# A change to a kernel

A Trainium2 kernel in Tile. Each change is traced through the code before it is run; then its result is given, and at the end why.

## The inputs

From the reference program:

~~~python
D_MODEL = 1024
BATCH = 1
SEQ = 512
DEPTH = 1
N_META = 16
D_MIX = D_MODEL
HEAD_DIM = 64
D_ATTN = D_MIX // 2
N_ATTN_HEADS = D_ATTN // HEAD_DIM
D_CONV = D_MIX - D_ATTN
N_CONV_GROUPS = D_CONV // HEAD_DIM
CONV_WIDTH = 3
D_FF = 4 * D_MODEL
Q_BLOCK = 128
EPS = 1e-5
NEG_INF = -1e30
D_IN_PROJ = 3 * D_ATTN + N_ATTN_HEADS + 3 * D_CONV
DEPTH_2 = 2
N_A_LAYERS = DEPTH_2 // 2
N_B_LAYERS = DEPTH_2 - N_A_LAYERS
PLE_DIM = 256
SSM_DIM = D_MODEL
SSM_GROUP_DIM = 16
SSM_GROUPS = SSM_DIM // SSM_GROUP_DIM
SSM_STATE = 64
SSM_CHUNK = 128
N_HEADS = 8
REL_BUCKETS = 32
REL_MAX_EXACT = REL_BUCKETS // 2
REL_MAX_DIST = 128
D_FF_2 = 2816
NEG_INF_2 = -1e30
EPS_2 = 1e-6
_drawn_inputs = setup_inputs
def setup_inputs(seed=0):
    out = dict(first_inputs(seed))
    for name, value in second_inputs(seed + 1).items():
        if name != "x":
            out[name + "_2"] = value
    return out
def setup_inputs(seed=0):
    import zlib
    import numpy as np
    out = dict(_drawn_inputs(seed))
    spreads = {}
    factors = {'out_norm_g': 3.296,
     'norm_mlp_g': 3.592,
     'ssm_norm_2': 5.74,
     'ssm_lambda_re_2': 64.0,
     'k_norm_2': 5.32,
     'attn_norm_2': 4.479,
     'q_norm_2': 3.967,
     'lambda_q1_2': 3.354,
     'lambda_k1_2': 6.48,
     'lambda_k2_2': 7.095,
     'ffn_conv_b_2': 2.773,
     'ple_norm_2': 5.587,
     'subln_2': 3.409}
    for name, (base, spread) in spreads.items():
        noise = np.random.default_rng([zlib.crc32(name.encode()), seed]).standard_normal(out[name].shape)
        drawn = base * np.exp(spread * noise) if base else spread * noise
        out[name] = __import__('jax').numpy.asarray(drawn.astype(out[name].dtype))
    for name, factor in factors.items():
        out[name] = (out[name] * factor).astype(out[name].dtype)
    return out
~~~

## The kernel

This version passes the check below. Parts that the changes do not touch are left out, as marked.

~~~python
import math
from contextlib import ExitStack, contextmanager
import numpy as np
import concourse.bass as bass
import concourse.tile as tile
from concourse import mybir
from concourse._compat import with_exitstack
F32 = mybir.dt.float32
FR = mybir.dt.float32r
I32 = mybir.dt.int32
AF = mybir.ActivationFunctionType
ALU = mybir.AluOpType
AX = mybir.AxisListType
P = 128
T = 512
TM = 528
D = 1024
# ... lines 18 to 21 left out
EPS2 = 1e-6
# ... lines 23 to 28 left out
def tm_chunks(key, kt0, kt1, c0, nc=512):
    out = []
    k = kt0
    if (kt1 - kt0) % 2:
        out.append((key, k, 1, c0, nc))
        k += 1
    while k < kt1:
        out.append((key, k, 2, c0, nc))
        k += 2
    return out
def weight_plan():
    c = []
    w = ("w_in", 0)
    c.append((w, 0, 8, 1536, 8))
    for m in range(4):
        c.append((w, 0, 8, 512 + 128 * m, 128))
        c.append((w, 0, 8, 128 * m, 128))
    c += tm_chunks(w, 0, 8, 1024)
    for m in range(4):
        for base in (2056, 2568, 1544):
            c.append((w, 0, 8, base + 128 * m, 128))
    for n in range(2):
        for k in YORDER[::2]:
            c.append((("w_out", 0), k, 2, 512 * n, 512))
    for q in range(4):
        for m in range(8):
            c.append((("w_ff1", 0), 0, 8, 128 * (8 * q + m), 128))
        for n in range(2):
            c += tm_chunks(("w_ff2", 0), 8 * q, 8 * q + 8, 512 * n)
    for s in range(4):
        c.append((("ssm_w_in_2", 0), 0, 4, 256 * s, 256))
        c.append((("ssm_w_in_2", 0), 4, 4, 256 * s, 256))
# ... lines 61 to 63 left out
    for l in range(2):
# ... lines 65 to 71 left out
        for a, b in PARTS:
            for i in range(a, b):
                c.append((("ffn_w_up_2", l), 0, 8, 2816 + 128 * i, 128))
                c.append((("ffn_w_up_2", l), 0, 8, 128 * i, 128))
# ... lines 76 to 82 left out
class Stream:
    def __init__(self, nc, raw, spl, wap, ahead, nraw):
# ... lines 85 to 88 left out
        for _, _, n, _, w in self.plan:
            self.off.append(self.off[-1] + P * n * w)
# ... lines 91 to 93 left out
    def skip_to(self, key):
        i = next(i for i, c in enumerate(self.plan) if c[0] == key)
# ... lines 96 to 106 left out
    def _split(self):
        j = self.n_split
        n = self.plan[j][2] * self.plan[j][4]
        while self.n_dma <= j:
# ... lines 111 to 113 left out
        if self.hi_on_act:
            self.nc.scalar.copy(t[:, 0, :n], r[:, :n])
# ... lines 116 to 120 left out
        while self.n_dma < min(j + 1 + self.nraw, len(self.plan)):
# ... lines 122 to 125 left out
    def fill(self, most=100):
        while most and self.n_split < min(self.n_done + self.ahead, len(self.plan)):
            self._split()
            most -= 1
    def get(self):
        j = self.n_get
        self.n_get += 1
        if j not in self.splt:
            self.fill()
        t = self.splt.pop(j)
        _, _, k, _, w = self.plan[j]
        return Chunk(t, k, w)
    def release(self, n=1):
        self.n_done += n
        self.fill()
class Chunk:
    def __init__(self, t, k, w):
        self.k, self.w = k, w
        self.hi = t[:, 0, :k * w].rearrange("p (k w) -> p k w", w=w)
        self.lo = t[:, 1, :k * w].rearrange("p (k w) -> p k w", w=w)
GAINS = {}
def _gains():
    o = 0
    for nm, n in (
        [(g, 8) for g in ("mix", "out", "mlp", "ssm", "ffn0", "ple0", "kv", "attn", "ffn1", "ple1")]
# ... lines 151 to 154 left out
    ):
        GAINS[nm] = (o, n)
# ... lines 157 to 169 left out
def pack(inp):
# ... lines 171 to 173 left out
    for (name, l), k0, nk, c0, w in weight_plan():
        a = f[name] if l is None else f[name][l]
        a = a[k0 * P:(k0 + nk) * P, c0:c0 + w].reshape(nk, P, w).transpose(1, 0, 2)
        parts.append(a.reshape(-1))
# ... lines 178 to 186 left out
    def put(nm, a):
        o, n = GAINS[nm]
# ... lines 189 to 209 left out
    out["pt"] = np.ascontiguousarray(f["p_2"][:, 0].transpose(0, 2, 1).reshape(2, 2, P, T).transpose(0, 2, 1, 3))
# ... lines 211 to 214 left out
    cr, ci = f["ssm_c_re_2"][0], f["ssm_c_im_2"][0]
    brn, bin_ = br.transpose(1, 0, 2), bi.transpose(1, 0, 2)
    crn, cin = cr.transpose(2, 0, 1), ci.transpose(2, 0, 1)
# ... lines 218 to 236 left out
class Kern:
    def __init__(self, ctx, tc, A, out, raw_bufs=3, spl_bufs=6):
        self.ctx, self.tc, self.nc, self.A, self.out = ctx, tc, tc.nc, A, out
        nc = self.nc
        pool = lambda name, bufs, **kw: ctx.enter_context(tc.tile_pool(name=name, bufs=bufs, **kw))
        self.const = pool("const", 1)
        self.misc = pool("misc", 1)
# ... lines 244 to 248 left out
        self.S = Stream(nc, self.rawp, self.splp, A["w"], spl_bufs, raw_bufs)
# ... lines 250 to 252 left out
    def mark(self, label):
        if MARKS is not None:
            MARKS.append((label, int(self.nc.get_next_instruction_name()[2:])))
    def G(self, dt=F32, name="g"):
        return self.gp.tile([P, GRAN], dt, tag="g", name=name)
    def bank(self):
        return self.psp.tile([P, 512], F32, tag="ps", name="ps")
    def consts(self):
# ... lines 261 to 268 left out
        self.ident = self.cst[:, 0:P]
# ... lines 270 to 272 left out
    def gain(self, nm, i=0):
        o, n = GAINS[nm]
# ... lines 275 to 281 left out
    def copy(self, out, in_, eng=None):
        if eng is None:
            self.flip ^= 1
            eng = "act" if self.flip else "dve"
        if eng == "act":
            self.nc.scalar.copy(out, in_)
        else:
            self.nc.vector.tensor_copy(out, in_)
    def rsqrt(self, out, in_):
        self.nc.gpsimd.tensor_tensor(out, in_, self.mhalf[:in_.shape[0], :in_.shape[1]], ALU.pow)
    def mm3(self, ps, lh, ll, rh, rl, start, stop):
        mm = self.nc.tensor.matmul
        mm(ps, lh, rh, start=start, stop=False)
        mm(ps, lh, rl, start=False, stop=False)
        mm(ps, ll, rh, start=False, stop=stop)
    def split(self, hi, lo, src, gain=None):
        nc = self.nc
        if gain is None:
            nc.scalar.copy(hi, src)
            nc.vector.tensor_tensor(lo, src, hi.bitcast(F32), ALU.subtract)
        else:
            nc.scalar.activation(hi, src, AF.Identity, scale=gain)
            nc.vector.scalar_tensor_tensor(lo, src, gain, hi.bitcast(F32), ALU.mult, ALU.subtract)
# ... lines 305 to 309 left out
    def background(self, n=1):
        while n and self.bg:
# ... lines 312 to 316 left out
    def acts(self, n=8):
        hi = self.G(FR, "ahi")[:, :n * T].rearrange("p (k t) -> p k t", t=T)
        lo = self.G(FR, "alo")[:, :n * T].rearrange("p (k t) -> p k t", t=T)
        return hi, lo
    def fm(self, act, c, ps, a, b):
        hi, lo = act
        n = c.k
        for k in range(n):
            self.mm3(ps, c.hi[:, k, :], c.lo[:, k, :], hi[:, k, a:b], lo[:, k, a:b], k == 0, k == n - 1)
    def fm_first(self, act, handlers):
        cs = [self.S.get() for _ in handlers]
        ps = [self.bank() for _ in handlers]
        for i, (c, p) in enumerate(zip(cs, ps)):
            self.fm(act, c, p[:, 0:256], 0, 256)
            if i == 0:
                self.run_deferred(1)
        self.run_deferred()
        for c, p, f in zip(cs, ps, handlers):
            self.fm(act, c, p[:, 256:512], 256, 512)
            self.S.release()
            f(p)
    def tm(self, act, nch, on_tt, tt_outer=False, after_chunk=None, hold=False):
        hi, lo = act
        S = self.S
        if not tt_outer:
            acc = [None] * 4
            k0 = 0
            for ci in range(nch):
                c = S.get()
                for tt in range(4):
                    if ci == 0:
                        acc[tt] = self.bank()
                    s = slice(tt * P, tt * P + P)
                    for k in range(c.k):
                        self.mm3(acc[tt], hi[:, k0 + k, s], lo[:, k0 + k, s], c.hi[:, k, :], c.lo[:, k, :],
                                 ci == 0 and k == 0, ci == nch - 1 and k == c.k - 1)
                    if ci == nch - 1:
                        on_tt(tt, acc[tt])
                k0 += c.k
                S.release()
                if after_chunk:
                    after_chunk()
        else:
            cs = [S.get() for _ in range(nch)]
            for tt in range(4):
                acc = self.bank()
                s = slice(tt * P, tt * P + P)
                k0 = 0
                for ci, c in enumerate(cs):
                    for k in range(c.k):
                        self.mm3(acc, hi[:, k0 + k, s], lo[:, k0 + k, s], c.hi[:, k, :], c.lo[:, k, :],
                                 ci == 0 and k == 0, ci == nch - 1 and k == c.k - 1)
                    k0 += c.k
                    if tt == 3:
                        S.release()
# ... lines 372 to 377 stand in the diff
class Norm:
    def __init__(self, K, dests, eps, perm=False):
        self.K, self.dests, self.eps, self.perm = K, dests, eps, perm
        self.ss0 = K.misc.tile([P, 4], F32, tag="ss0", name="ss0", bufs=3)
        self.ss = K.misc.tile([P, 4], F32, tag="ss", name="ss", bufs=3)
        self.r = K.misc.tile([P, 4], F32, tag="r", name="r", bufs=3)
    def half(self, tt, n):
        K, nc = self.K, self.K.nc
        junk = K.misc.tile([P, 512], F32, tag="junk", name="junk")
        c = slice(tt, tt + 1)
        t = self.ss0 if n == 0 else self.ss
        nc.scalar.activation(junk, K.h[:, tt, n * 512:n * 512 + 512], AF.Square, accum_out=t[:, c])
        if n == 0:
            nc.vector.tensor_scalar(t[:, c], t[:, c], 1.0 / D, self.eps, ALU.mult, ALU.add)
        else:
            nc.vector.scalar_tensor_tensor(t[:, c], t[:, c], 1.0 / D, self.ss0[:, c], ALU.mult, ALU.add)
            K.rsqrt(self.r[:, c], t[:, c])
    def scale(self, tt):
        K, nc = self.K, self.K.nc
        xs = K.misc.tile([P, D], F32, tag="xs", name="xs", bufs=2)
        nc.vector.tensor_scalar(xs, K.h[:, tt, :], self.r[:, tt:tt + 1], None, ALU.mult)
        K.defer.append(lambda: self.transpose(tt, xs))
    def transpose(self, tt, xs):
        K, nc = self.K, self.K.nc
        for b in range(2):
            ps = K.bank()
            for q in range(4):
                kt = 4 * b + q
                nc.tensor.transpose(ps[:, q * P:q * P + P], xs[:, kt * P:kt * P + P], K.ident)
            for q in range(4):
                kt = 4 * b + q
                src = ps[:, q * P:q * P + P]
                for g, dst in self.dests:
                    if g is None:
                        if q == 3:
                            nc.scalar.copy(dst[:, 4 * b:4 * b + 4, tt * P:tt * P + P],
                                           ps.rearrange("p (k t) -> p k t", t=P))
                        continue
                    hi, lo = dst
                    if not self.perm:
                        s = slice(tt * P, tt * P + P)
                        K.split(hi[:, kt, s], lo[:, kt, s], src, K.gain(g, kt))
                    else:
                        sv = src.rearrange("p (j b s) -> p s b j", b=4, s=2)
                        j0 = 16 * (tt % 2)
                        hv, lv = (t[:, kt, :].rearrange("p (s h b j) -> p s h b j", s=2, h=2, b=4)
                                  [:, :, tt // 2, :, j0:j0 + 16] for t in (hi, lo))
                        nc.scalar.activation(hv, sv, AF.Identity, scale=K.gain(g, kt))
                        for s in range(2):
                            nc.vector.scalar_tensor_tensor(lv[:, s], sv[:, s], K.gain(g, kt),
                                                           hv[:, s].bitcast(F32), ALU.mult, ALU.subtract)
def block1_mixer(K):
    nc, A, S = K.nc, K.A, K.S
    ctx = ExitStack()
    pool = ctx.enter_context(K.tc.tile_pool(name="b1", bufs=1))
# ... lines 433 to 440 left out
    xtok = K.G(name="xtok")[:, :4 * D].rearrange("p (a d) -> p a d", d=D)
    mtok = K.G(name="mtok")[0:16, :D]
# ... lines 443 to 463 left out
    nc.vector.tensor_scalar(ss, ss, 1.0 / D, EPS1, ALU.mult, ALU.add)
# ... lines 465 to 469 left out
    def bcast_r():
        pb, pm = K.bank(), K.bank()
        sh = [P, 4, P]
        nc.vector.tensor_tensor(dg, K.ident.unsqueeze(1).to_broadcast(sh), rs[:, 0:4].unsqueeze(2).to_broadcast(sh), ALU.mult)
        dm = tg[0:16, 2560:2576]
        nc.vector.tensor_scalar(dm, K.ident[0:16, 0:16], rs[0:16, 4:5], None, ALU.mult)
        nc.tensor.matmul(pb, K.ones, dg.rearrange("p a t -> p (a t)"), start=True, stop=True)
        nc.tensor.matmul(pm[:, 0:16], K.ones[0:16, :], dm, start=True, stop=True)
        nc.scalar.copy(rbc[:, 16:], pb)
        nc.scalar.copy(rbc[:, 0:16], pm[:, 0:16])
        nc.vector.tensor_tensor(r2, rbc, rbc, ALU.mult)
    HV = ((0, 264), (264, 528))
    def fm_meta(c, m=P):
        ps = [K.bank(), K.bank()]
        for k in range(KT):
            for p, (a, b) in zip(ps, HV):
                K.mm3(p[:m, :264], c.hi[:, k, :], c.lo[:, k, :], xhi[:, k, a:b], xlo[:, k, a:b], k == 0, k == KT - 1)
        return ps
    cf = S.get()
    fps = fm_meta(cf, 8)
    S.release()
# ... lines 491 to 508 left out
    def gates2():
        pb = K.bank()
        for qb in range(4):
            nc.tensor.transpose(pb[:, qb * 8:qb * 8 + 8], cum[:, 16 + qb * P:16 + qb * P + P], K.ident[0:8, 0:8])
        nc.scalar.copy(cq.rearrange("p a h -> p (a h)"), pb[:, 0:32])
    for m in range(4):
        c = S.get()
        kps = fm_meta(c)
        S.release()
        c = S.get()
        qps = K.bank()
        K.fm(xact, c, qps, 16, TM)
        S.release()
# ... lines 522 to 537 left out
    ptm = K.misc.tile([P, D], F32, tag="xs", name="ptm", bufs=2)[0:16, 0:512]
    ckp = ctx.enter_context(K.tc.tile_pool(name="b1c", bufs=2))
    yhi, ylo = K.acts()
# ... lines 541 to 549 left out
    def stage_a(h):
# ... lines 551 to 553 left out
        m, r = h // 2, slice(64 * (h % 2), 64 * (h % 2) + 64)
        base = 1344 * (h % 2)
        nm = ckp.tile([P, 4], F32, tag="nm", name="nm")
        l = ckp.tile([P, 4], F32, tag="l", name="l")
        for qb in range(4):
# ... lines 559 to 561 left out
            pa = K.bank()
# ... lines 563 to 565 left out
            else:
                pb = K.bank()
# ... lines 568 to 573 left out
            nc.vector.tensor_reduce(nm[:, qb:qb + 1], s, AX.X, ALU.min)
            nc.scalar.activation(s, s, AF.Exp, bias=nm[:, qb:qb + 1], scale=-1.0, accum_out=l[:, qb:qb + 1])
        ls[h] = l
    ytok = {}
    def stage_t(h):
        base = 1344 * (h % 2)
        for qbs, eng in (((0, 1), "dve"), ((2,), "act"), ((3,), "dve")):
            pt = K.bank()
            o0 = PTO[qbs[0]]
            for qb in qbs:
                s = tg[:, base + OFF[qb]:]
                for i in range(qb + 1):
                    o = PTO[qb] - o0 + i * P
                    nc.tensor.transpose(pt[:, o:o + P], s[:, 16 + i * P:16 + i * P + P], K.ident)
            n = PTO[qbs[-1]] + P * (qbs[-1] + 1) - o0
            K.copy(PTS[:, o0:o0 + n], pt[:, :n], eng)
        pm = K.bank()
        for qb in range(4):
            s = tg[:, base + OFF[qb]:]
            nc.tensor.transpose(pm[0:16, qb * P:qb * P + P], s[:, 0:16], K.ident)
        K.copy(ptm, pm[0:16, :], "act")
    def stage_b(h):
        o = K.bank()
        hs = slice(h * 64, h * 64 + 64)
        for qb in range(4):
            oq = o[:, qb * 64:qb * 64 + 64]
            nc.tensor.matmul(oq, ptm[:, qb * P:qb * P + P], vm[:, hs], start=True, stop=False)
            for i in range(qb + 1):
                t = PTO[qb] + i * P
                nc.tensor.matmul(oq, PTS[:, t:t + P], v[:, i, hs], start=False, stop=i == qb)
# ... lines 604 to 607 left out
        sq = K.misc.tile([P, 512], F32, tag="junk", name="junk")[:, 0:256].rearrange("p (a e) -> p a e", e=64)
# ... lines 609 to 619 left out
    def stage_c(m):
        y = ytok.pop(m)
        pt = K.bank()
        for a in range(4):
            nc.tensor.transpose(pt[:, a * P:a * P + P], y[:, a, :], K.ident)
        K.split(yhi[:, YORDER.index(m), :], ylo[:, YORDER.index(m), :], pt, K.gain("out", m))
# ... lines 626 to 628 left out
    def conv_step(i):
        m, w = divmod(i, 3)
        c = S.get()
# ... lines 632 to 635 left out
        elif w == 1:
# ... lines 637 to 644 left out
        else:
            ps = K.bank()
# ... lines 647 to 649 left out
        S.release()
    def conv_norm(m):
        ps = K.bank()
        nc.tensor.matmul(ps, K.blk, t_sq, start=True, stop=True)
# ... lines 654 to 659 left out
    def on_v(tt, ps):
        nc.scalar.activation(v[:, tt, :], ps, AF.Identity, scale=rs[:, tt:tt + 1])
    mps = K.bank()
    acc = [K.bank() for _ in range(4)]
    for ci in range(4):
        c = S.get()
        for tt in range(4):
            s = slice(16 + tt * P, 16 + tt * P + P)
            for k in range(2):
                kk = 2 * ci + k
                K.mm3(acc[tt], xhi[:, kk, s], xlo[:, kk, s], c.hi[:, k, :], c.lo[:, k, :], kk == 0, kk == 7)
            if ci == 3:
                on_v(tt, acc[tt])
        for k in range(2):
            kk = 2 * ci + k
            K.mm3(mps[0:16, :], xhi[:, kk, 0:16], xlo[:, kk, 0:16], c.hi[:, k, :], c.lo[:, k, :], kk == 0, kk == 7)
        S.release()
    nc.scalar.activation(vm, mps[0:16, :], AF.Identity, scale=rs[0:16, 4:5])
    ci = 0
    pend_c = None
    for h in range(8):
        stage_t(h)
        if h < 7:
            stage_a(h + 1)
        for _ in range(2 if h % 2 == 0 else 1):
            conv_step(ci)
            ci += 1
        stage_b(h)
        if ci % 3 == 0:
            conv_norm(ci // 3 - 1)
        if pend_c is not None:
            stage_c(pend_c)
# ... lines 692 to 695 left out
    K.h = K.G(name="h")[:, :4 * D].rearrange("p (a d) -> p a d", d=D)
    nc.sync.dma_start(K.h, A["xtok"].rearrange("(a p) d -> p a d", p=P))
    order = K.acts()
    nm = Norm(K, [("mlp", order)], EPS1)
    def on0(tt, ps):
        K.add_h(tt, 0, ps)
        nm.half(tt, 0)
    def on1(tt, ps):
        K.add_h(tt, 1, ps)
        nm.half(tt, 1)
        nm.scale(tt)
    K.defer.append(lambda: stage_c(pend_c))
    n_chunk = iter(range(4))
    K.tm((yhi, ylo), 4, on0, after_chunk=lambda: next(n_chunk) == 1 and K.run_deferred())
    K.tm((yhi, ylo), 4, on1, tt_outer=True, hold=True)
    ctx.close()
    return order
def block1_ffn(K, act):
    nc, S = K.nc, K.S
    ctx = ExitStack()
    pool = ctx.enter_context(K.tc.tile_pool(name="ff", bufs=2))
    nxt = None
    K.bg = s5_prepare(K, pool)
    for q in range(4):
        K.mark('ff%d' % q)
        ahi, alo = K.acts()
        def relu2(m):
            def f(ps):
                r = pool.tile([P, T], F32, tag="r", name="r")
                nc.scalar.activation(r, ps, AF.Relu)
                nc.scalar.activation(r, r, AF.Square)
                K.split(ahi[:, m, :], alo[:, m, :], r)
# ... lines 728 to 732 left out
        while m < 8:
            c = S.get()
            ps = K.bank()
            K.fm(act, c, ps, 0, T)
            S.release()
# ... lines 738 to 740 left out
        if q < 3:
            for n in range(2):
                K.tm((ahi, alo), 4, lambda tt, ps: K.add_h(tt, n, ps), after_chunk=lambda: K.background(2))
        else:
            K.background(1000)
            yield_act = K.acts()
            fin = FinalNorm(K, yield_act, pool)
            K.tm((ahi, alo), 4, fin.on0)
            K.tm((ahi, alo), 4, fin.on1, tt_outer=True)
            nxt = yield_act
    ctx.close()
    return nxt
class FinalNorm:
    def __init__(self, K, act, pool):
        self.K = K
        self.n1 = Norm(K, [], EPS1)
        self.n2 = Norm(K, [("ssm", act)], EPS2, perm=True)
        self.gb = K.G(name="gb")[:, 0:D]
        f = K.A["fing"]
        K.nc.sync.dma_start(self.gb, bass.AP(f.tensor, f.offset, [[0, P], [1, D]]))
        self.hg = K.G(name="hg")[:, :4 * D].rearrange("p (a d) -> p a d", d=D)
        self.sg = K.misc.tile([P, 8], F32, tag="sg", name="sg")
    def half(self, tt, n):
        K, nc = self.K, self.K.nc
        s = slice(n * 512, n * 512 + 512)
        nc.vector.tensor_tensor(self.hg[:, tt, s], K.h[:, tt, s], self.gb[:, s], ALU.mult)
        junk = K.misc.tile([P, 512], F32, tag="junk", name="junk")
        nc.scalar.activation(junk, self.hg[:, tt, s], AF.Square, accum_out=self.sg[:, 4 * n + tt:4 * n + tt + 1])
# ... lines 769 to 772 left out
    def on1(self, tt, ps):
        K, nc = self.K, self.K.nc
        c = slice(tt, tt + 1)
# ... lines 776 to 778 left out
        w = self.sg[:, 4 + tt:5 + tt]
        nc.vector.tensor_tensor(w, w, self.sg[:, c], ALU.add)
        nc.vector.tensor_scalar(w, w, 1.0 / D, None, ALU.mult)
        nc.vector.scalar_tensor_tensor(w, self.n1.ss[:, c], EPS2, w, ALU.mult, ALU.add)
        K.rsqrt(self.n2.r[:, c], w)
        xs = K.misc.tile([P, D], F32, tag="xs", name="xs", bufs=2)
        nc.vector.tensor_scalar(xs, self.hg[:, tt, :], self.n2.r[:, c], None, ALU.mult)
        K.defer.append(lambda: self.n2.transpose(tt, xs))
# ... lines 787 to 805 left out
def exp_steps(V, o, x, t):
    n, r, q = t
    M, A, S = ALU.mult, ALU.add, ALU.subtract
# ... lines 809 to 826 left out
def s5_prepare(K, pool):
# ... lines 828 to 832 left out
    d = lambda nm, shape: K.dram.tile(shape, F32, name=nm)
# ... lines 834 to 836 left out
    K.vd, K.od, K.csd, K.td = (d(n, [P, 8192]) for n in ("vd", "od", "csd", "td"))
    K.a8 = K.const.tile([P, 64], F32, name="a8")
# ... lines 839 to 848 left out
    lr, li, mag, th, t1, t2, t3, sn, cs, abr, abi, fr, fi, c8, s8, m8 = (small() for _ in range(16))
# ... lines 850 to 853 left out
    dsk = pool.tile([16, 64], F32, name="dsk", bufs=1)
    p2w = pool.tile([P, 960], F32, name="p2w", bufs=1)
    p1 = bc[:, 1024:1600].rearrange("p (g k) -> p g k", k=9)
# ... lines 857 to 863 left out
    tmp = pool.tile([P, 1152], F32, name="tmpo", bufs=1)
# ... lines 865 to 946 left out
        def f():
            ps = K.bank()
            for i, s in enumerate(srcs):
                nc.tensor.transpose(ps[0:64, i * 64:i * 64 + 64], s, K.ident[0:64, 0:64])
            evac(ps)
# ... lines 952 to 956 left out
        for h, sg in ((LOH, 1.0), (HIH, -1.0)):
# ... lines 958 to 1008 left out
    def bbar_g2():
# ... lines 1010 to 1015 left out
        for ri, o in enumerate((o_r, o_i)):
# ... lines 1017 to 1021 left out
    def batch(gb):
        gs = slice(gb * 8, gb * 8 + 8)
# ... lines 1024 to 1032 left out
        def vcomp():
# ... lines 1034 to 1036 left out
            pt = nc.gpsimd.tensor_tensor
            pt(vv[:, :, 0], a_r, b_r, M)
            pt(vv[:, :, 1], a_i, b_i, M)
            pt(vv[:, :, 0], vv[:, :, 0], vv[:, :, 1], SB)
            pt(b_i, a_r, b_i, M)
            pt(b_r, a_i, b_r, M)
            pt(vv[:, :, 1], b_i, b_r, AD)
            dma(K.vd[:, gb * 1024:gb * 1024 + 1024], t[:, 2048:3072])
        def oxc(i):
            def f():
                sh = [P, 8, 9, 16]
                ox = oxv()
                if i == 0:
                    V.tt(ox, p1[:, gs, :].unsqueeze(3).to_broadcast(sh), c1[:, gs, :].unsqueeze(2).to_broadcast(sh), M)
                else:
                    t4 = tmp.rearrange("p (g k c) -> p g k c", k=9, c=16)
                    V.tt(t4, p2[:, gs, :].unsqueeze(3).to_broadcast(sh), c2[:, gs, :].unsqueeze(2).to_broadcast(sh), M)
                    V.tt(ox, ox, t4, AD)
                    dma(K.od[:, gb * 1024:gb * 1024 + 1024].rearrange("p (g x) -> p g x", x=P),
                        ox[:, :, 1:9, :].rearrange("p g k c -> p g (k c)"))
            return f
        def kcomp(half):
            def f():
                ox = oxv()
                ps = K.bank()
                for i in range(4):
                    g = 4 * half + i
                    nc.tensor.matmul(ps[0:16, i * P:i * P + P], bb[:, gb * 8 + g, :],
                                     ox[:, g, 0:8, :].rearrange("p k c -> p (k c)"), start=True, stop=True)
                ks = tmp[0:16, 512:1024].rearrange("p (g x) -> p g x", x=P)
                nc.scalar.copy(ks.rearrange("p g x -> p (g x)"), ps[0:16, :])
                g0 = gb * 8 + 4 * half
                x = tmp[0:16, 0:64].rearrange("p (g c) -> p g c", c=16)
                V.tt(x, dsk[:, g0:g0 + 4].unsqueeze(2).to_broadcast([16, 4, 16]),
                     K.ident[0:16, 0:16].unsqueeze(1).to_broadcast([16, 4, 16]), M)
                V.tt(ks[:, :, 0:16], ks[:, :, 0:16], x, AD)
                dma(dap(ext, g0 * 240 + 112, [[15360, 16], [240, 4], [1, P]]), ks)
            return f
        def rot(levels):
            def f():
                if "t" not in st:
                    st["t"] = K.G(name="pt")
                t = st["t"]
                pl = t[:, 0:1536].rearrange("p (r g j) -> p r g j", r=3, j=64)
                if levels[0] == 0:
                    nc.vector.memset(pl[:, 0:3:2, :, 0:1], 0.0)
                    nc.vector.memset(pl[:, 1, :, 0:1], 1.0)
                for k in levels:
                    m = 1 << k
                    sh = [P, 2, 8, m]
                    cm = pwc[:, k, gs].unsqueeze(1).unsqueeze(3).to_broadcast(sh)
                    sm_ = pws[:, k, gs].unsqueeze(1).unsqueeze(3).to_broadcast(sh)
                    x = t[:, 1536:1536 + 16 * m].rearrange("p (r g j) -> p r g j", r=2, j=m)
                    V.tt(x, pl[:, 0:2, :, 0:m], sm_, M)
                    V.tt(pl[:, 1:3, :, m:2 * m], pl[:, 1:3, :, 0:m], cm, M)
                    V.tt(pl[:, 1:3, :, m:2 * m], pl[:, 1:3, :, m:2 * m], x, AD)
                    if k < 5:
                        V.ts(pl[:, 0, :, m:2 * m], pl[:, 2, :, m:2 * m], -1.0, M)
                if levels[-1] == 5:
                    dma(K.csd[:, gb * 1024:gb * 1024 + 1024], t[:, 512:1536])
# ... lines 1097 to 1104 left out
    tasks.append(toeplitz)
    return tasks
def s5_layer(K, act):
    nc, S = K.nc, K.S
    M, AD, SB = ALU.mult, ALU.add, ALU.subtract
    V = Vec(nc)
    hi, lo = act
    ghi, glo = K.acts()
    ctx = ExitStack()
    pool = ctx.enter_context(K.tc.tile_pool(name="s5", bufs=2))
    uts = {}
    mag = K.misc.tile([P, 8, 64], F32, tag="junk", name="mag")
    scr = K.misc.tile([P, D], F32, tag="xs", name="scr", bufs=2)
    before = scr.rearrange("p (i g j) -> p i g j", i=2, j=64)
    yt = K.misc.tile([P, 8, 8, 16], F32, tag="xs", name="yt", bufs=2)
# ... lines 1120 to 1132 left out
    def u(s, jh, cs):
        ps = K.bank()
        pv = ps.rearrange("p (g s c) -> p s g c", s=2, c=16)
        for par in range(2):
            cols = slice(par * 256 + jh * P, par * 256 + jh * P + P)
            for k in range(KT):
                c = cs[k // 4]
                wh, wl = (t[:, k % 4, :].rearrange("p (g c) -> p g c", c=16) for t in (c.hi, c.lo))
                K.mm3(pv[:, par], hi[:, k, cols], lo[:, k, cols], wh, wl, k == 0, k == KT - 1)
# ... lines 1142 to 1144 left out
    def vmul(b):
        (t, cs), ut = where_v[b], uts[b // 2]
        ps = K.bank()
# ... lines 1148 to 1150 left out
        cos, sin = cs[:, 0:512], cs[:, 512:1024]
        a = pool.tile([P, 512], F32, tag="a", name="a")
        bt = pool.tile([P, 512], F32, tag="b", name="b")
        nc.scalar.copy(a[64:128], ps[0:64])
        nc.scalar.copy(a[0:64], ps[64:128])
# ... lines 1156 to 1160 left out
        nc.scalar.copy(bt[64:128], a[0:64])
        nc.scalar.copy(bt[0:64], a[64:128])
# ... lines 1163 to 1166 left out
    def ymul(b):
        (t, oc), ut = where_o[b], uts[b // 2]
        r = slice(64 * (b % 2), 64 * (b % 2) + 64)
        for h in range(2):
            ps = K.bank()
# ... lines 1172 to 1178 left out
    def gt(b):
        r = slice(64 * (b % 2), 64 * (b % 2) + 64)
        ps = K.bank()
        for s in range(8):
            nc.tensor.transpose(ps[:, s * 64:s * 64 + 64], yt[r, s].rearrange("p g c -> p (g c)"), K.ident[r, r])
        src = ps.rearrange("p (s j) -> p j s", j=64)
        h, l = (t[:, b, :].rearrange("p (j s) -> p j s", s=8) for t in (ghi, glo))
        nc.scalar.copy(h, src)
        nc.vector.tensor_tensor(l, src, h.bitcast(F32), SB)
    acc = []
    def gate(i):
        c = S.get()
        for tt in range(4):
            if i == 0:
                acc.append(K.bank())
            s = slice(tt * P, tt * P + P)
            for k in range(2):
                kk = 2 * i + k
                K.mm3(acc[tt], ghi[:, kk, s], glo[:, kk, s], c.hi[:, k, :], c.lo[:, k, :], kk == 0, kk == 7)
        S.release()
    def uset(s, mid=None):
        cs = [S.get(), S.get()]
        u(s, 0, cs)
        if mid:
            mid()
        u(s, 1, cs)
        S.release(2)
# ... lines 1206 to 1254 left out
    pool = ctx.enter_context(K.tc.tile_pool(name="glu", bufs=1))
    nxt = K.acts()
    nm = Norm(K, [("ffn0", nxt)], EPS2)
# ... lines 1258 to 1261 left out
    def on_val(n):
        def f(tt, ps):
            x = sig[:, tt, :]
            nc.vector.tensor_tensor(x, x, ps, M)
            K.add_h(tt, n, x)
            nm.half(tt, n)
            if n:
                nm.scale(tt)
        return f
    for tt in range(4):
        on_gate(tt, acc[tt])
    K.tm(g, 4, on_val(0))
    K.tm(g, 4, on_gate)
    K.tm(g, 4, on_val(1), tt_outer=True, hold=True)
    ctx.close()
    return nxt
def conv_ffn(K, act, l):
    nc, S = K.nc, K.S
    ctx = ExitStack()
    pool = ctx.enter_context(K.tc.tile_pool(name="cf", bufs=2))
    nxt = None
    nm = None
    keep = {}
    for pi, (a, b) in enumerate(PARTS):
        K.mark('cffn%d.%d' % (l, pi))
        n = b - a
        ahi, alo = K.acts(n)
# ... lines 1289 to 1297 left out
            def f(ps):
                keep[i] = conv(22 + i, ps, "cv")
            return f
        def gate(i):
            def f(ps):
                c = conv(i, ps, "cg")
                nc.scalar.activation(c, c, AF.Gelu_apprx_tanh)
                v = keep.pop(i)
                nc.vector.tensor_tensor(v, v, c, ALU.mult)
                K.split(ahi[:, i - a, :], alo[:, i - a, :], v)
            return f
        hs = [f for i in range(a, b) for f in (val(i), gate(i))]
        if pi == 0:
            K.fm_first(act, hs[:3])
            hs = hs[3:]
        for f in hs:
            c = S.get()
            ps = K.bank()
            K.fm(act, c, ps, 0, T)
            S.release()
            f(ps)
            K.background()
        nch = (n + 1) // 2
        if pi < 2:
            for h in range(2):
                K.tm((ahi, alo), nch, lambda tt, ps: K.add_h(tt, h, ps), after_chunk=K.background)
        else:
            nxt = K.acts()
            nm = Norm(K, [(f"ple{l}", nxt)], EPS2)
            def on0(tt, ps):
                K.add_h(tt, 0, ps)
                nm.half(tt, 0)
            def on1(tt, ps):
                K.add_h(tt, 1, ps)
                nm.half(tt, 1)
                nm.scale(tt)
            K.tm((ahi, alo), nch, on0)
            K.tm((ahi, alo), nch, on1, tt_outer=True)
    ctx.close()
    return nxt
def ple(K, act, l, after):
    nc, S = K.nc, K.S
    ctx = ExitStack()
    pool = ctx.enter_context(K.tc.tile_pool(name="ple", bufs=2))
    pp = K.G(name="pp")[:, :4 * D].rearrange("p (a d) -> p a d", d=D)
    phi, plo = K.pt[l]
    K.mark('ple%d' % l)
    i = 0
    for n in range(2):
        c = S.get()
        for tt in range(4):
            ps = K.bank()
            s = slice(tt * P, tt * P + P)
            for k in range(2):
                K.mm3(ps, phi[:, k, s], plo[:, k, s], c.hi[:, k, :], c.lo[:, k, :], k == 0, k == 1)
            nc.scalar.copy(pp[:, tt, n * 512:n * 512 + 512], ps)
# ... lines 1354 to 1356 left out
        S.release()
    def on(n):
        def f(tt, ps):
            g = pool.tile([P, 512], F32, tag="sg", name="sg")
            nc.scalar.activation(g, ps, AF.Sigmoid)
            nc.vector.tensor_tensor(g, g, pp[:, tt, n * 512:n * 512 + 512], ALU.mult)
            K.add_h(tt, n, g)
            after(tt, n)
        return f
    K.tm(act, 4, on(0), tt_outer=True)
    K.tm(act, 4, on(1), tt_outer=True)
    ctx.close()
def load_p(K, l, pool):
    nc = K.nc
    st = {}
    hi = pool.tile([P, 2, T], FR, tag="phi", name="phi", bufs=1)
    lo = pool.tile([P, 2, T], FR, tag="plo", name="plo", bufs=1)
    def load():
        st["r"] = K.misc.tile([P, D], F32, tag="xs", name="praw", bufs=2).rearrange("p (k t) -> p k t", t=T)
        nc.sync.dma_start(st["r"], K.A["pt"][l])
    def split():
        K.split(hi, lo, st.pop("r"))
    K.pt[l] = (hi, lo)
    return [load, split]
def attention_prepare(K):
    nc, A = K.nc, K.A
    V = Vec(nc)
    K.strip = K.dram.tile([8, P * 640], F32, name="strip")
    K.nlam = K.const.tile([P, 1], F32, name="nlam")
    K.qkg = K.const.tile([P, 1], F32, name="qkg")
    K.subg = K.const.tile([P, 1], F32, name="subg")
# ... lines 1388 to 1392 left out
    def strip():
        t = st["t"]
        for i in range(2):
            ps = K.bank()
            nc.tensor.matmul(ps[0:8, 0:320], t[0:33, 640:648], t[0:33, 320 * i:320 * i + 320], start=True, stop=True)
            nc.scalar.copy(t[0:8, 1024 + 320 * i:1344 + 320 * i], ps[0:8, 0:320])
# ... lines 1399 to 1416 left out
def diff_attention(K, qact, raw, before_kv):
    nc, S = K.nc, K.S
    V = Vec(nc)
    ctx = ExitStack()
    pool = ctx.enter_context(K.tc.tile_pool(name="da", bufs=2))
    heads = lambda nm: K.G(name=nm)[:, :8 * T].rearrange("p (h t) -> p h t", t=T)
    qT = heads("qT")
    def qk_norm(dst, n, gain):
        def f(tt, ps):
            sq = K.misc.tile([P, 512], F32, tag="junk", name="junk")
            so = pool.tile([P, 8], F32, tag="so8", name="so8")
            r = pool.tile([P, 8], F32, tag="r8", name="r8")
            y = pool.tile([P, 512], F32, tag="y", name="y")
            v8 = lambda t: t.rearrange("p (g d) -> p g d", d=64)
            nc.scalar.activation(sq, ps, AF.Square)
            nc.vector.tensor_reduce(so, v8(sq), AX.X, ALU.add)
            V.ts(so, so, 1.0 / 64, ALU.mult, EPS2, ALU.add)
            K.rsqrt(r, so)
            V.tt(v8(y), v8(ps), r.unsqueeze(2).to_broadcast([P, 8, 64]), ALU.mult)
            def t():
                pt = K.bank()
                for i in range(4):
                    nc.tensor.transpose(pt[:, i * P:i * P + P], y[:, i * P:i * P + P], K.ident)
                o = dst[:, 4 * n:4 * n + 4, tt * P:tt * P + P]
                src = pt.rearrange("p (h t) -> p h t", t=P)
                if gain is None:
                    nc.scalar.copy(o, src)
                else:
                    nc.scalar.activation(o, src, AF.Identity, scale=gain)
            K.defer.append(t)
        return f
    K.mark('q')
    for n in range(2):
        K.tm(qact, 4, qk_norm(qT, n, K.qkg), tt_outer=True)
        if n == 0:
            kact = K.acts()
            for k in range(KT):
                K.split(kact[0][:, k, :], kact[1][:, k, :], raw[:, k, :], K.gain("kv", k))
    K.mark('k')
    kT = heads("kT")
    for n in range(2):
        K.tm(kact, 4, qk_norm(kT, n, None), tt_outer=True)
    v = K.G(name="v")[:, :4 * D].rearrange("p (a e) -> p a e", e=D)
    sg = K.G(name="sg")
    P1 = [0, 128, 384, 768]
    strips = {}
    sums = {}
    def load_strip(h):
        t = pool.tile([P, 512], F32, tag="strip", name="strip")
        nc.sync.dma_start(t, bass.AP(K.strip.tensor, K.strip.offset + h * P * 640 + 127, [[639, P], [1, 512]]))
        strips[h] = t
    def p1_of(h, qb):
        o = 1280 * (h % 2) + P1[qb]
        return sg[:, o:o + P * (qb + 1)]
    def stage_a(h):
        st = strips.pop(h)
        m = pool.tile([P, 4, 2], F32, tag="m", name="m")
        l = pool.tile([P, 4, 2], F32, tag="l", name="l")
        for qb in range(4):
            n = P * (qb + 1)
            p1 = p1_of(h, qb)
            o2 = 2560 + 512 * (qb % 2)
            p2 = sg[:, o2:o2 + n]
            for c, p in enumerate((p1, p2)):
                r = slice(64 * c, 64 * c + 64)
                ps = K.bank()
                nc.tensor.matmul(ps[:, :n], qT[r, h, qb * P:qb * P + P], kT[r, h, 0:n], start=True, stop=True)
                nc.vector.tensor_tensor_reduce(p, ps[:, :n], st[:, 384 - P * qb:512], 1.0, -3.0e38, ALU.add, ALU.max,
                                               m[:, qb, c:c + 1])
            V.ts(m[:, qb], m[:, qb], -1.0, ALU.mult)
            for c, p in enumerate((p1, p2)):
                nc.scalar.activation(p, p, AF.Exp, bias=m[:, qb, c:c + 1], accum_out=l[:, qb, c:c + 1])
            nc.vector.reciprocal(l[:, qb], l[:, qb])
            V.tt(l[:, qb, 1:2], l[:, qb, 1:2], K.nlam, ALU.mult)
            V.ts(p1, p1, l[:, qb, 0:1], ALU.mult)
            V.stt(p1, p2, l[:, qb, 1:2], p1, ALU.mult, ALU.add)
# ... lines 1493 to 1511 stand in the diff
        y = pool.tile([P, 512], F32, tag="y", name="y")
        v4 = lambda t: t.rearrange("p (a e) -> p a e", e=P)
        nc.scalar.activation(sq, o, AF.Square)
        nc.vector.tensor_reduce(so, v4(sq), AX.X, ALU.add)
        V.ts(so, so, 1.0 / P, ALU.mult, EPS2, ALU.add)
        K.rsqrt(r, so)
        V.tt(v4(y), v4(o), r.unsqueeze(2).to_broadcast([P, 4, P]), ALU.mult)
        ys[h] = y
    def stage_c(h):
        y = ys.pop(h)
        pt = K.bank()
        for a in range(4):
            nc.tensor.transpose(pt[:, a * P:a * P + P], y[:, a * P:a * P + P], K.ident)
        K.split(ohi[:, h, :], olo[:, h, :], pt, K.subg)
    def on_v(n):
        def f(tt, ps):
            nc.scalar.copy(v[:, tt, n * 512:n * 512 + 512], ps)
        return f
    K.mark('attn')
    load_strip(0)
# ... lines 1532 to 1538 stand in the diff
    acc = []
    def wo(i):
        c = S.get()
        for tt in range(4):
            if i == 0:
                acc.append(K.bank())
            s = slice(tt * P, tt * P + P)
            for k in range(2):
                kk = 2 * i + k
                K.mm3(acc[tt], ohi[:, kk, s], olo[:, kk, s], c.hi[:, k, :], c.lo[:, k, :], kk == 0, kk == 7)
            if i == 3:
                K.add_h(tt, 0, acc[tt])
# ... lines 1551 to 1563 stand in the diff
        nm.scale(tt)
    K.mark('wo')
    stage_c(7)
    wo(3)
    K.tm((ohi, olo), 4, on1, tt_outer=True, hold=True)
    ctx.close()
    return nxt
def dump(K):
    for tt in range(4):
        K.nc.sync.dma_start(K.out[tt * P:tt * P + P, :], K.h[:, tt, :])
@with_exitstack
def kernel_body(ctx: ExitStack, tc: tile.TileContext, A, out, stop=None):
    K = Kern(ctx, tc, A, out)
    nc = tc.nc
    K.pt = {}
    if True:
        act = block1_mixer(K)
        if stop == "mixer":
            return dump(K)
        act = block1_ffn(K, act)
        K.mark('s5')
        if stop == "block1":
            return dump(K)
        act = s5_layer(K, act)
        if stop == "s5":
            return dump(K)
        pctx = ExitStack()
        ppool = pctx.enter_context(tc.tile_pool(name="pp", bufs=1))
        K.bg = load_p(K, 0, ppool) + attention_prepare(K)
        act = conv_ffn(K, act, 0)
        K.background(100)
        if stop == "ffn0":
            pctx.close()
            return dump(K)
        qact = K.acts()
        raw = K.G(name="xn")[:, :KT * T].rearrange("p (k t) -> p k t", t=T)
        nm = Norm(K, [("attn", qact), (None, raw)], EPS2)
        def after(tt, n):
            nm.half(tt, n)
            if n:
                nm.scale(tt)
# ... lines 1605 to 1614 left out
        ppool = pctx.enter_context(tc.tile_pool(name="pp2", bufs=1))
        K.bg = load_p(K, 1, ppool)
        act = conv_ffn(K, act, 1)
        K.background(100)
        if stop == "ffn1":
            pctx.close()
            return dump(K)
        def store(tt, n):
            s = slice(n * 512, n * 512 + 512)
# ... lines 1624 to 1626 left out
def kernel(**inputs):
# ... lines 1628 to 1632 left out
    out = nc.dram_tensor("out", (T, D), F32, kind="ExternalOutput").ap()
# ... lines 1634 to 1636 left out
    return r.results[0]["out"].reshape(1, T, D)
~~~

## The check

Each version is built for the chip and then run in the instruction-level simulator with its race detector on. The run must end, and the outputs must be finite and agree with the reference within bounds. A version can fail by a data race, a semaphore race, a deadlock, NaN or inf, wrong values, a read of memory that it has not written, or a refusal by the build. The simulator fills memory that was never written with NaN and refuses most reads of bytes that still belong to an earlier tile. Tile gives a tile its slot at its first write; tiles of one tag take their slots in the order in which the code first writes them, while other ready work may be reordered; a deadlock over slots is found when the kernel is built.

## Change 1, to the kernel above

~~~diff
--- before.py
+++ after.py
@@ -372,6 +372,26 @@
                 if not (hold and tt == 3):
                     self.run_deferred()
                 on_tt(tt, acc)
+    def tm_steps(self, act, nch, on_tt):
+        hi, lo = act
+        cs = []
+        def piece(tt):
+            def f():
+                while len(cs) < nch:
+                    cs.append(self.S.get())
+                acc = self.bank()
+                s = slice(tt * P, tt * P + P)
+                k0 = 0
+                for ci, c in enumerate(cs):
+                    for k in range(c.k):
+                        self.mm3(acc, hi[:, k0 + k, s], lo[:, k0 + k, s], c.hi[:, k, :], c.lo[:, k, :],
+                                 ci == 0 and k == 0, ci == nch - 1 and k == c.k - 1)
+                    k0 += c.k
+                    if tt == 3:
+                        self.S.release()
+                on_tt(tt, acc)
+            return f
+        return [piece(tt) for tt in range(4)]
     def add_h(self, tt, n, ps):
         s = self.h[:, tt, n * 512:n * 512 + 512]
         self.nc.vector.tensor_tensor(s, s, ps, ALU.add)
@@ -1493,19 +1513,25 @@
         if h + 2 < 8:
             load_strip(h + 2)
     ys = {}
+    pts = K.misc.tile([P, D], F32, tag="xs", name="pts", bufs=2)
+    PT = [pts[:, 0:128], pts[:, 128:384], sg[:, 3584:3968], pts[:, 384:896]]
+    def stage_t(h):
+        for qbs, eng in (((0, 1), "act"), ((2,), "dve"), ((3,), "act")):
+            pt = K.bank()
+            n = 0
+            for qb in qbs:
+                p1 = p1_of(h, qb)
+                for i in range(qb + 1):
+                    nc.tensor.transpose(pt[:, n:n + P], p1[:, i * P:i * P + P], K.ident)
+                    n += P
+            K.copy(pts[:, 0:384] if len(qbs) == 2 else PT[qbs[0]], pt[:, :n], eng)
     def stage_b(h):
         o = K.bank()
         hs = slice(h * P, h * P + P)
         for qb in range(4):
-            p1 = p1_of(h, qb)
-            n = P * (qb + 1)
-            pt = K.bank()
             for i in range(qb + 1):
-                nc.tensor.transpose(pt[:, i * P:i * P + P], p1[:, i * P:i * P + P], K.ident)
-            sb = pool.tile([P, 512], F32, tag="pt", name="pt")
-            K.copy(sb[:, :n], pt[:, :n], "act")
-            for i in range(qb + 1):
-                nc.tensor.matmul(o[:, qb * P:qb * P + P], sb[:, i * P:i * P + P], v[:, i, hs], start=i == 0, stop=i == qb)
+                nc.tensor.matmul(o[:, qb * P:qb * P + P], PT[qb][:, i * P:i * P + P], v[:, i, hs],
+                                 start=i == 0, stop=i == qb)
         sq = K.misc.tile([P, 512], F32, tag="junk", name="junk")
         so = pool.tile([P, 4], F32, tag="so", name="so")
         r = pool.tile([P, 4], F32, tag="ro", name="ro")
@@ -1532,7 +1558,7 @@
     load_strip(1)
     K.tm(kact, 4, on_v(0), tt_outer=True)
     stage_a(0)
-    K.tm(kact, 4, on_v(1), tt_outer=True)
+    v1 = K.tm_steps(kact, 4, on_v(1))
     ohi, olo = K.acts()
     nxt = K.acts()
     nm = Norm(K, [("ffn1", nxt)], EPS2)
@@ -1551,13 +1577,16 @@
                 nm.half(tt, 0)
         S.release()
     for h in range(8):
+        stage_t(h)
         if h < 7:
             stage_a(h + 1)
+        if h < 4:
+            v1[h]()
+        elif h < 7:
+            wo(h - 4)
         stage_b(h)
         if h:
             stage_c(h - 1)
-        if h > 1 and h % 2 == 0:
-            wo(h // 2 - 1)
     def on1(tt, ps):
         K.add_h(tt, 1, ps)
         nm.half(tt, 1)
~~~

### Trace

1. Diff hunks, in order.
   - `tm_steps` is added. It returns four closures. The first gets `nch` chunks and the fourth releases them. Each closure takes one PSUM bank (tag `ps`) and calls `on_tt`.
   - In `diff_attention`, `pts` is a new `[P, D]` tile of tag `xs` in `misc` (bufs=2). `PT` maps qb to three ranges of `pts` and to `sg[:, 3584:3968]`. `stage_t` does the transposes and copies. `stage_b` loses its transposes and the pool tile `pt`, and reads `PT`.
   - `K.tm(kact, 4, on_v(1), tt_outer=True)` becomes `v1 = K.tm_steps(kact, 4, on_v(1))`. The second half of `v` is now made inside the head loop.
   - The head loop now runs `stage_t(h)`, `stage_a(h + 1)`, `v1[h]` or `wo(h - 4)`, `stage_b(h)`, `stage_c(h - 1)`. The old `wo(h // 2 - 1)` after `stage_c` is gone.

2. `tm_steps` by hand. With nch = 4, `v1[0]` fills `cs` with four chunks of k = 2 (the count 4 matches the `K.tm` call it replaces). For tt = 0, `k0` goes 0, 2, 4, 6, and start is true only at ci = 0, k = 0. Stop is true at ci = 3, k = 1, inside the third product of `mm3`. `v1[1]` and `v1[2]` reuse `cs` with `k0 = 0` reset in `f`. `v1[3]` calls `S.release()` four times. Could `wo` get a chunk ahead of the v chunks? `wo(0)` comes at h = 4, after `v1[3]` at h = 3, so the order of `get` is unchanged. Four chunks held against `spl_bufs=6` also fits, because nothing else in h = 0..3 calls `get`.

3. Second half of `v`. `on_v(1)` writes `v[:, tt, 512:1024]`. `stage_b(h)` reads columns `h*128` to `h*128+128`. Heads 0..3 read 0..511, written by `K.tm(kact, 4, on_v(0), ...)`. Head 4 is the first to read column 512, and `v1[0..3]` ran at h = 0..3. Each head finds its values.

4. Transposed probabilities. For h = 0 the first group does qb 0 (one block) and qb 1 (two blocks), so n = 384, and copies to `pts[:, 0:384]`. `PT[0]` is 0:128 and `PT[1]` is 128:384, so the blocks line up. qb 2 gives n = 384 into `sg[:, 3584:3968]`, whose width is 384. qb 3 gives n = 512 into `pts[:, 384:896]`. The largest PSUM use is 512 fp32, one bank. The copies run on ScalarE and VectorE, both of which the Trainium skill's PSUM page lets read PSUM.

5. Does `sg[:, 3584:3968]` meet another user? p1 ranges are 0..1279 for even h and 1280..2559 for odd h. p2 starts at 2560 or 3072 and is at most 512 wide: qb = 3 gives 3072..3583. The new range starts at 3584, so nothing overlaps. `GRAN` is in an omitted line. `K.G(...)[:, :4 * D]` elsewhere needs 4096 columns, and 3968 lies inside that.

6. Order of p1 and `pts`. `stage_t(0)` reads p1 of parity 0, then `stage_a(1)` writes parity 1. `stage_t(1)` overwrites `pts` after `stage_b(0)` has read it in program order, and Tile records that write-after-read and makes its semaphores. The `xs` slot of `pts` is held through `stage_b(7)`. The next printed `xs` user is `nm.scale` in `on1`, after the loop, so neither slot waits on itself.

7. Banks. `wo(0)` at h = 4 takes four long-lived banks in `acc`; previously this was at h = 2. At that point the other stages take a bank, evacuate it and go on, so four remaining banks cycle.

8. Tag `g` slots. `kact` is now read until `v1[3]` at h = 3, while `ohi` and `olo` get slots at their first write, `stage_c(0)` at h = 1. Live tiles at h = 1 are `K.h`, `qT`, `kT`, `v`, `sg`, two for `kact`, and `ohi`, `olo`: nine. The bufs count of the pool is in omitted lines, so whether nine fit is not shown. This stays open and weighs only as a possibility.

9. `wo` against `stage_c`. `wo(i)` reads `ohi[:, kk, s]` and `olo[:, kk, s]` for kk = 2i and 2i + 1. `stage_c(h)` writes them through `K.split(ohi[:, h, :], olo[:, h, :], pt, K.subg)`.
   - h = 4: `wo(0)` reads kk 0 and 1. `stage_c(0)` ran at h = 1 and `stage_c(1)` at h = 2. Both are written.
   - h = 5: `wo(1)` reads kk 2 and 3. `stage_c(2)` ran at h = 3 and `stage_c(3)` at the end of h = 4. Written, with no trip to spare.
   - h = 6: `wo(2)` reads kk 4 and 5. `stage_c(4)` ran at the end of h = 5. `stage_c(5)` is `stage_c(h - 1)` at h = 6, which stands after `wo(h - 4)` and `stage_b(6)` in the same trip.

   So at h = 6 the matmuls with kk = 5 read `ohi[:, 5, :]` and `olo[:, 5, :]` before any instruction has written them under that tile.

10. Can something else write plane 5 first, or can the scheduler repair the order? `ohi, olo = K.acts()` returns fresh tiles of tag `g`, and the only printed writer is `stage_c`. Tile takes dependencies from trace order: the read is traced before the write, so the edge is read-then-write. `stage_c(5)` is held behind `wo(2)`, and no schedule puts it earlier. The old loop ran `wo(h // 2 - 1)` after `stage_c(h - 1)`, giving `wo(2)` after `stage_c(5)`; the move takes that away. The slot earlier held other `g` tiles, so those bytes belong to an earlier tile or were never written. The simulator refuses the former and holds NaN in the latter.

11. Remaining places. `wo(3)` after `stage_c(7)` reads planes 6 and 7: `stage_c(6)` ran at h = 7, so both are written. `K.tm((ohi, olo), ...)` follows them. The deferred kT transposes still run inside `K.tm(kact, 4, on_v(0), ...)`, before `stage_a(0)`.

12. Weighing. The read of plane 5 in `wo(2)` at h = 6 is certain on every schedule. The slot count of step 8 could stop the build earlier, but only with a pool size that is not printed. Wrong values would need the read to be let through. The forecast is a refused read of bytes that the new tile has not written.

Verdict before the run: it reads memory that it has not written, or goes out of bounds (chance of passing: 3 in 100).

### Result

The version read memory that it had not written, or went out of bounds.

~~~text
RuntimeError: Attempt to read data for sbuf tensor ahi_11123 (id: 862) accessed memory that's potentially conflicting with
  - ahi_10371 (line 257, id: 771)
~~~

## Trying a fix

Step 9 found it: `wo(2)` at h = 6 reads plane 5 before `stage_c(5)`. `ahi_11123` (id 862), the tensor read, is likely `ohi`; `ahi_10371` (id 771), made at line 257 in `G`, is the slot's earlier tile. `wo(h - 4)` must run one trip later.

~~~diff
--- before.py
+++ after.py
@@ -1583,6 +1583,6 @@
         if h < 4:
             v1[h]()
-        elif h < 7:
-            wo(h - 4)
+        elif h > 4:
+            wo(h - 5)
         stage_b(h)
         if h:
~~~

`wo(0)`, `wo(1)` and `wo(2)` now run at h = 5, 6 and 7. Their highest planes 1, 3 and 5 are written at h = 2, 4 and 6, and `wo(3)` still follows `stage_c(7)`. Chunk order is unchanged, and the four `acc` banks are taken one trip later. The build already accepted the changed slots of tag `g`. A race or wrong value hidden by the early stop remains possible, but the printed ranges show none. Chance of passing: 92 in 100.

The patched version passed the check.

The pass confirms that with `wo(h - 5)` no plane of `ohi` or `olo` is read before its `stage_c`; the patched version was not run on a chip. The patch cures the fault. It gives up the filler at h = 4, where nothing now stands between `stage_a(5)` and `stage_b(4)`. The cause's "must run one trip later" is too strong: `wo(h - 4)` placed after `stage_c(h - 1)` in the same trip would also be in order.

## Why change 1 failed

The deciding rule is that Tile takes dependencies from trace order, so a read traced before its writer is never made to wait for it. The refusal of a read of bytes that still belong to an earlier tile comes from the stated check. Before the change, `wo(h // 2 - 1)` stood after `stage_c(h - 1)`, which protected these lines.

A chip would be harmed too: by the code the matmuls would add products of stale bytes into `acc`, which goes into `K.h` (not run).

The trace in hindsight. Step 9 decided the case and step 10 closed the escape through scheduling; both hold.

Step 8 left open whether nine `g` tiles fit, since the pool size is in left-out lines. The failing version reached the simulator's read check, so no slot deadlock stopped its build. The patched version keeps the overlap of `kact` with `ohi` and `olo` in trace order and passed, so no slot deadlock stopped its build either; this does not show that nine are live together. Steps 5 and 7 also leaned on left-out sizes, `GRAN` and the count of PSUM banks in the pool; the pass showed no fault in either.

To carry over. When a change moves a consumer within a software-pipelined loop, list for each trip the planes it reads and the trip and position where each is written, down to the last trips, since the first ones can be in order while a later one is not.
